# A change to a kernel

A Trainium2 kernel in raw Bass. Each change is traced through the code before it is run; then its result is given, and at the end why.

## The inputs

From the reference program:

~~~python
D_MODEL = 1024
BATCH = 1
SEQ = 256
DEPTH = 2
HEAD_DIM = 64
N_HEADS = D_MODEL // HEAD_DIM
N_HEADS_A = N_HEADS // 2
N_KV_A = N_HEADS_A // 4
N_HEADS_B = N_HEADS - N_HEADS_A
D_FF = 4 * D_MODEL
GRID_W = 64
AXIAL_THETA = 10000.0
ROPE_THETA = 500000.0
ROPE_DIM = HEAD_DIM // 4
BLOCK_Q = 128
DILATED_PATTERNS = ((128, 1), (512, 4), (2048, 16))
NORM_EPS = 1e-6
NEG_INF = -1e30
QA_W = N_HEADS_A * HEAD_DIM
KVA_W = N_KV_A * HEAD_DIM
QB_W = N_HEADS_B * HEAD_DIM
IN_W = QA_W + 2 * KVA_W + 3 * QB_W
MIX_W = QA_W + QB_W
D_A = D_MODEL // 2
HEAD_A = 64
N_HEADS_A_2 = D_A // HEAD_A
LORA_DECAY = 64
LORA_ICLR = 64
LORA_GATE = 128
N_DIR = 2
C_RWKV = 3 * D_A + N_DIR * LORA_DECAY + N_DIR * LORA_ICLR + LORA_GATE
RWKV_SPLITS = [D_A, 2 * D_A, 3 * D_A, 3 * D_A + N_DIR * LORA_DECAY,
               3 * D_A + N_DIR * LORA_DECAY + N_DIR * LORA_ICLR]
DECAY_SCALE = math.exp(-0.5)
GN_EPS = 64e-5
HEAD_B = 64
D_B = D_MODEL // 2
N_HEADS_B_2 = D_B // (2 * HEAD_B)
def setup_inputs(seed=0):
    out = dict(first_inputs(seed))
    for name, value in second_inputs(seed + 1).items():
        if name != "x":
            out[name + "_2"] = value
    return out
def setup_inputs(seed=0):
    import zlib
    import numpy as np
    out = dict(_drawn_inputs(seed))
    spreads = {}
    factors = {'q_norm': 4.014,
     'k_norm': 4.505,
     'out_norm_b': 2.768,
     'norm_ffn1_2': 4.372,
     'ln_x_g_2': 23.565,
     'ln_x_b_2': 21.74,
     'q_gain_2': 8.0,
     'k_gain_2': 8.0,
     'subln_g_2': 15.478,
     'norm_ffn2_2': 5.373}
    for name, (base, spread) in spreads.items():
        noise = np.random.default_rng([zlib.crc32(name.encode()), seed]).standard_normal(out[name].shape)
        drawn = base * np.exp(spread * noise) if base else spread * noise
        out[name] = __import__('jax').numpy.asarray(drawn.astype(out[name].dtype))
    for name, factor in factors.items():
        out[name] = (out[name] * factor).astype(out[name].dtype)
    return out
~~~

## The kernel

This version passes the check below. Parts that the changes do not touch are left out, as marked.

~~~python
from contextlib import ExitStack
import concourse.bass as bass
from concourse import mybir
F32 = mybir.dt.float32
ALU = mybir.AluOpType
ACT = mybir.ActivationFunctionType
AX = mybir.AxisListType
P = 128
S = 256
D = 1024
DT = D // P
NORM_EPS = 1e-6
BANK = 512
SLOT = 4096
class Core:
    def __init__(self, nc, ctx):
        self.nc = nc
        self.psum = ctx.enter_context(nc.psum_tensor("psum", [P, 8, BANK], F32))
        self.slots = [ctx.enter_context(nc.sbuf_tensor(f"weight_slot{s}", [P, SLOT], F32)) for s in range(2)]
        self.xT = ctx.enter_context(nc.sbuf_tensor("xT", [P, DT, S], F32))
        self.hT = ctx.enter_context(nc.sbuf_tensor("hT", [P, DT, S], F32))
        self.scratch = ctx.enter_context(nc.sbuf_tensor("scratch", [P, 2 * DT, S], F32))
        self.sq, self.root = self.scratch[:, 0:DT, :], self.scratch[:, DT:2 * DT, :]
        self.rstd = ctx.enter_context(nc.sbuf_tensor("rstd", [P, S], F32))[:, :]
        self.square_sum = ctx.enter_context(nc.sbuf_tensor("square_sum", [P, S], F32))[:, :]
        self.eps = ctx.enter_context(nc.sbuf_tensor("eps", [P, 4], F32))
        self.used = []
    def sem(self, name):
        s = self.nc.alloc_semaphore(name)
        self.used.append(s)
        return s
# ... lines 32 to 47 left out
def in_pairs(eng, n_chunks, first_slot, chunk, unrolled=0, after=0):
    pairs = n_chunks // 2
    begin, looped = after // 2, max(pairs - unrolled - after // 2, 0)
    def one(c, turn, place):
        chunk(c, turn, (first_slot + place) % 2)
    if looped > 1:
        with eng.Fori(0, looped) as i:
            one(2 * i + 2 * begin, i + begin, 0)
            one(2 * i + 2 * begin + 1, i + begin, 1)
        begin += looped
    for i in range(begin, pairs):
        one(2 * i, i, 0)
        one(2 * i + 1, i, 1)
# ... lines 61 to 67 stand in the diff
        self.landed = [core.sem(f"{name}_landed{s}") for s in range(2)]
# ... lines 69 to 77 stand in the diff
            sp.dma_start(dst, src).then_inc(self.landed[slot], 16)
    def prefetch(self, sp):
# ... lines 80 to 152 stand in the diff
    squared_dve = core.sem(f"{name}_squared_dve")
    summed = core.sem(f"{name}_summed")
    rooted = core.sem(f"{name}_rooted")
    inverted = core.sem(f"{name}_inverted")
    sq, root = core.sq, core.root
    n = len(groups)
    with nc.Block() as block:
        @block.sync
        def _(sp):
            if loads is not None:
                loads(sp)
        @block.gpsimd
        def _(pool):
            if beside is not None:
                beside.pool(pool, 4)
        @block.scalar
        def _(act):
            for g in groups:
                a, b = g[0], g[(len(g) - 1) // 2]
                act.activation(sq[:, a - groups[0][0]:b + 1 - groups[0][0], :], src[:, a:b + 1, :],
                               ACT.Square).then_inc(squared_act, 1)
            if beside is not None:
                beside.act(act, 2)
            for i in range(n):
                act.wait_ge(summed, i + 1)
                act.activation(root[:, i, :], core.psum[:, i, 0:S], ACT.Sqrt, bias=core.eps[:, 0:1],
                               scale=1.0 / width).then_inc(rooted, 1)
            if beside is not None:
                beside.act(act, 2)
        @block.tensor
        def _(pe):
# ... lines 184 to 186 left out
            for i, g in enumerate(groups):
# ... lines 188 to 195 left out
                last.then_inc(summed, 1)
# ... lines 197 to 199 left out
        def _(dve):
            for g in groups:
                if len(g) > 1:
                    a, b = g[(len(g) - 1) // 2 + 1], g[-1]
                    dve.tensor_tensor(sq[:, a - groups[0][0]:b + 1 - groups[0][0], :], src[:, a:b + 1, :],
                                      src[:, a:b + 1, :], ALU.mult).then_inc(squared_dve, 1)
            for i, g in enumerate(groups):
                dve.wait_ge(rooted, i + 1)
                dve.reciprocal(root[:, i, :], root[:, i, :]).then_inc(inverted, 1)
                dve.wait_ge(inverted, i + 1)
                for t in g:
                    dve.scalar_tensor_tensor(dst[:, t, :], src[:, t, :], gains(t), root[:, i, :],
                                             ALU.mult, ALU.mult)
def open_layer(core, name, load_params, gain, first_stream, later=(), at_hand=()):
    nc = core.nc
    landed = core.sem(f"{name}_landed")
    with nc.Block() as block:
        @block.sync
        def _(sp):
            for dst, src in load_params:
                sp.dma_start(dst, src).then_inc(landed, 16)
            first_stream.prefetch(sp)
            for dst, src, sem in later:
                sp.dma_start(dst, src).then_inc(sem, 16)
            sp.wait_ge(landed, 16 * len(load_params))
            for sem, value in at_hand:
                sp.wait_ge(sem, value)
        @block.scalar
        def _(act):
            act.activation(core.sq[:, :, :], core.xT[:], ACT.Square)
        @block.vector
        def _(dve):
            dve.wait_ge(landed, 16 * len(load_params))
            for t in range(DT):
                dve.tensor_scalar(core.hT[:, t, :], core.xT[:, t, :], gain[:, t:t + 1], None, ALU.mult)
def scaled_tiles(core, dst, n_tiles, extra=None):
    def dve_chunk(dve, c, turn, slot, banks, ready, act_done):
        for j in range(n_tiles):
            ready(j)
            last = dve.tensor_tensor(dst[:, bass.ds(c * n_tiles + j, 1), :], banks[j].unsqueeze(1),
                                     core.rstd.unsqueeze(1), ALU.mult)
        if extra is not None:
            extra(dve, c)
        return last
    return dve_chunk
def adding(core, name, n_tiles, scale, gain=None):
    if gain is None:
        def dve_chunk(dve, c, turn, slot, banks, ready, act_done):
            for j in range(n_tiles):
                ready(j)
                at = core.xT[:, bass.ds(c * n_tiles + j, 1), :]
                last = dve.scalar_tensor_tensor(at, banks[j].unsqueeze(1), scale, at, ALU.mult, ALU.add)
            return last
        return {"act_chunk": None, "dve_chunk": dve_chunk}, None
    added = core.sem(f"{name}_added")
    summed = core.sem(f"{name}_squares_summed")
    def opening(dve):
        dve.memset(core.square_sum, 0.0).then_inc(summed, 1)
    def dve_chunk(dve, c, turn, slot, banks, ready, act_done):
        for j in range(n_tiles):
            ready(j)
            at = core.xT[:, bass.ds(c * n_tiles + j, 1), :]
            dve.scalar_tensor_tensor(at, banks[j].unsqueeze(1), scale, at, ALU.mult, ALU.add).then_inc(added, 1)
        for j in range(n_tiles):
            dve.wait_ge(added, c * n_tiles + j + 1)
            last = dve.tensor_scalar(core.hT[:, bass.ds(c * n_tiles + j, 1), :],
                                     core.xT[:, bass.ds(c * n_tiles + j, 1), :],
                                     gain[:, bass.ds(c * n_tiles + j, 1)], None, ALU.mult)
        for j in range(n_tiles):
            dve.wait_ge(act_done, n_tiles * turn + j + 1)
            dve.wait_ge(summed, c * n_tiles + j + 1)
            dve.tensor_tensor(core.square_sum, core.square_sum, core.sq[:, slot * n_tiles + j, :], ALU.add)\
               .then_inc(summed, 1)
        return last
    def act_chunk(act, c, turn, slot, banks, ready, act_done):
        for j in range(n_tiles):
# ... lines 276 to 282 stand in the diff
        return core.slots[s][:, 0:k_tiles * cols].rearrange("p (k n) -> p k n", n=cols)
    def load(c, s):
        return [(slot_view(s), view[layer, :, :, bass.ts(c, cols)])]
    def tiles(s):
        return [[(slot_view(s)[:, k, j * P:(j + 1) * P], src[:, k, :]) for k in range(k_tiles)]
                for j in range(cols // P)]
    return Stream(core, name, n_chunks, load, tiles, act_chunk, dve_chunk, **options)
class Background:
    def __init__(self, core, name, first_slot, n_chunks, load, pieces):
        self.core, self.first_slot, self.load, self.pieces, self.n_chunks = core, first_slot, load, pieces, n_chunks
        self.landed = [core.sem(f"{name}_landed{s}") for s in range(2)]
        self.made, self.copied, self.scaled = (core.sem(f"{name}_{x}") for x in ("made", "copied", "scaled"))
        self.n_loads = len(load(0, 0))
        self.at = {"pe": 0, "act": 0, "pool": 0}
    def issue(self, sp, c, slot):
        for dst, src in self.load(c, slot):
            sp.dma_start(dst, src).then_inc(self.landed[slot], 16)
    def release_slot(self, sp, c):
        sp.wait_ge(self.made, max(i for i, piece in enumerate(self.pieces) if piece[0] == c - 2) + 1)
    def reload(self, sp, c):
        self.release_slot(sp, c)
        self.issue(sp, c, (self.first_slot + c) % 2)
    def pe(self, pe, n):
        for i in range(self.at["pe"], self.at["pe"] + n):
            c, products, _ = self.pieces[i]
            slot = (self.first_slot + c) % 2
            if i == 0 or self.pieces[i - 1][0] != c:
                pe.wait_ge(self.landed[slot], 16 * self.n_loads * (c // 2 + 1))
            if i >= 2:
                pe.wait_ge(self.copied, i - 1)
            products = products(slot)
# ... lines 314 to 323 left out
    def pool(self, pool, n):
        for i in range(self.at["pool"], self.at["pool"] + n):
            out = self.pieces[i][2]
            pool.wait_ge(self.copied, i + 1)
            pool.tensor_tensor(out, out, self.core.rstd, ALU.mult).then_inc(self.scaled, 1)
        self.at["pool"] += n
HD = 64
A_TILES = range(0, 5)
VA_TILE = 5
QB_TILE, KB_TILE, VB_TILE = 6, 10, 14
PROJ_TILES = 18
def window_projection(core, w_in, layer, proj, first_slot):
# ... lines 336 to 338 left out
    def load(c, s):
        first = (QB_TILE + 4 * c) * P
        return [(slot_view(s), view[layer, :, :, first:first + 4 * P])]
    def products(j):
# ... lines 343 to 345 left out
def rope_stage(core, proj, values, k_swapped, cst, beside, next_stream):
# ... lines 347 to 355 left out
    tiles = [(t, "A", t < 4) for t in A_TILES] + [(t, "B", t < KB_TILE) for t in range(QB_TILE, VB_TILE)]
# ... lines 357 to 359 left out
        def _(sp):
            for c in range(2):
                beside.release_slot(sp, 3 + c)
                next_stream.issue(sp, c, (next_stream.first_slot + c) % 2)
# ... lines 364 to 396 left out
        def _(act):
            def store(i):
                act.wait_ge(turned, i + 1)
                act.activation(values[:, :, i * P:(i + 1) * P],
                               core.psum[:, 4 + i % 2, 0:S].rearrange("p (k c) -> p k c", k=2),
                               ACT.Copy).then_inc(stored, 1)
            beside.act(act, 6)
            store(0)
            act.wait_ge(keys_swapped, 1)
            act.activation(k_swapped[:, :], core.psum[:, 5, 0:S], ACT.Copy).then_inc(keys_copied, 1)
            beside.act(act, 2)
            for i in range(1, len(v_tiles)):
                store(i)
# ... lines 410 to 425 left out
        def _(dve):
            for i, (t, kind, is_q) in enumerate(tiles):
                sin = cst[f"sin{kind}{'q' if is_q else 'k'}"]
                dve.wait_ge(swapped, i + 1)
                if i >= 2:
                    dve.wait_ge(rotated, i - 1)
                dve.tensor_tensor(core.root[:, i % 2, :], core.psum[:, i % 4, 0:S], sin, ALU.mult)\
                   .then_inc(by_sin, 1)
                dve.wait_ge(by_sin, i + 1)
                dve.wait_ge(by_cos, i + 1)
                dve.tensor_tensor(proj[:, t, :], proj[:, t, :], core.root[:, i % 2, :], ALU.add)\
                   .then_inc(rotated, 1)
def attention_stage(core, proj, values, k_swapped, yT, cst, work):
# ... lines 439 to 444 left out
    inverted = core.sem("att_inverted")
# ... lines 446 to 467 left out
    def before(h):
        return sum(is_biased(i) for i in range(h + 1))
    with nc.Block() as block:
# ... lines 471 to 529 left out
        def _(dve):
# ... lines 531 to 534 left out
            def peak(h):
# ... lines 536 to 539 left out
                if is_biased(h):
                    dve.tensor_tensor(biased_s[:, h % DEEP, :, :], scores, cst["window"], ALU.add)\
                       .then_inc(biased, 1)
                    dve.wait_ge(biased, before(h))
                    scores = biased_s[:, h % DEEP, :, :]
                dve.tensor_reduce(negmax[:, h % DEEP, :], scores, AX.X, ALU.max, negate=True).then_inc(maxed, 1)
            def normalize(h):
                dve.wait_ge(exped, 2 * (h + 1))
                dve.reciprocal(sums[:, h % DEEP, :], sums[:, h % DEEP, :]).then_inc(inverted, 1)
                dve.wait_ge(inverted, h + 1)
# ... lines 550 to 560 left out
class Pack:
    def __init__(self):
        self.at, self.width = {}, 0
# ... lines 564 to 581 left out
def first_block(core, layers, w):
    nc = core.nc
    ctx = ExitStack()
    with ctx:
        def sb(name, shape):
            return ctx.enter_context(nc.sbuf_tensor(name, shape, F32))
# ... lines 588 to 594 left out
        core.ones = cst["ones"]
        proj = sb("proj", [P, PROJ_TILES, S])
        yT = sb("yT", [P, DT, S])
        uT = sb("uT", [P, 32, S])
# ... lines 599 to 609 left out
            def _(sp):
                sp.dma_start(core.xT[:], w["x"]).then_inc(x_landed, 16)
                sp.dma_start(consts[:], w["first_consts"]).then_inc(start_loads, 16)
                sp.dma_start(final[:], w["final_norm"]).then_inc(start_loads, 16)
                sp.wait_ge(x_landed, 16)
            @block.vector
            def _(dve):
                dve.memset(core.eps[:, 0:1], NORM_EPS)
                dve.memset(core.eps[:, 1:2], GN_EPS)
        share = core.second_consts.shape[1] // layers
        assert share * layers == core.second_consts.shape[1]
        with nc.Fori(0, layers) as layer:
            def relu_scaled(dve, c, turn, slot, banks, ready, act_done):
                for j in range(4):
                    ready(j)
                    if j == 0:
                        dve.wait_ge(squared[slot], turn + 1)
                    last = dve.scalar_tensor_tensor(relu[:, slot, j, :], banks[j], 0.0, core.rstd, ALU.max, ALU.mult)
# ... lines 628 to 630 left out
            def squares(act, c, turn, slot, banks, ready, act_done):
                for j in range(4):
                    if j < 3:
                        act.wait_ge(scaled[slot], 3 * turn + j + 1)
                    else:
                        act.wait_ge(up.evacuated[slot], turn + 2)
                    last = act.activation(uT[:, bass.ds(c * 4 + j, 1), :], relu[:, slot, j, :].unsqueeze(1),
                                          ACT.Square)
                last.then_inc(squared[slot], 1)
            scaled = [core.sem(f"up_scaled{s}") for s in range(2)]
            squared = [core.sem(f"up_squared{s}") for s in range(2)]
            def up_opening(dve):
                for s in range(2):
                    dve.sem_inc(squared[s], 1)
            out_adds, out_opening = adding(core, "out", 2, 1.0, par["norm2"])
            down_adds, _ = adding(core, "down", 1, 1.0)
            project = plain_stream(core, "proj", w["w_in"][:, :, 0:QB_TILE * P], layer, DT, 2, 384, core.hT,
                                   dve_chunk=scaled_tiles(core, proj, 3))
# ... lines 649 to 655 stand in the diff
                         core.second_landed)], [(start_loads, 32)])
            project.run(then=window_project, squares=[core.sq[:, t, :] for t in range(DT)])
            norm_stage(core, "qk_norm", proj, proj,
                       lambda t: par["q_norm" if t < 4 else "k_norm"][:, 0:1],
                       [[t] for t in A_TILES], cst["head_ones"], HD, lambda sp: window_project.reload(sp, 2),
                       window_project)
            rope_stage(core, proj, values, k_swapped, cst, window_project, out)
# ... lines 663 to 671 stand in the diff
        core.close_layer()
        core.release()
F2 = 2816
F2T = F2 // P
G_DIRS = 2
R_TILE, K_TILE, V_TILE, DW_TILE, DA_TILE, DG_TILE = 0, 4, 8, 12, 13, 14
DQ_TILE, DK_TILE, DV_TILE = 15, 19, 23
PT = 27
# ... lines 680 to 684 left out
def second_params():
    p = Pack()
    for name, n in (("norm_ffn1", DT), ("norm_mix", DT), ("norm_ffn2", DT), ("mu", 15), ("w0", 8), ("a0", 8),
# ... lines 688 to 691 left out
def second_consts():
    p = Pack()
    for name, n in (("ident", P), ("ones", P), ("head_ones", P), ("alibi", 4 * 2 * S), ("keep", 2 * 2 * P),
# ... lines 695 to 697 left out
def swiglu_streams(core, name, w_gate_up, w_down, layer, uT, work, gain=None):
    view = w_gate_up.rearrange("l (k p) (b n) -> l p k b n", p=P, b=2)
    gated = core.sem(name + "_gated")
    scaled = core.sem(name + "_scaled")
    def slot_view(s):
        return core.slots[s][:].rearrange("p (k b n) -> p k b n", k=DT, b=2)
    def load(c, s):
        return [(slot_view(s)[:, :, b, :], view[layer, :, :, b, bass.ts(c, 256)]) for b in range(2)]
    def tiles(s):
        return [[(slot_view(s)[:, k, b, j * P:(j + 1) * P], core.hT[:, k, :]) for k in range(DT)]
                for j in range(2) for b in range(2)]
    def act_chunk(act, c, turn, slot, banks, ready, act_done):
        for j in range(2):
            act.wait_ge(scaled, 2 * c + j + 1)
            act.activation(work[:, slot, 2 + j, :], work[:, slot, j, :], ACT.Sigmoid).then_inc(act_done, 1)
    def dve_chunk(dve, c, turn, slot, banks, ready, act_done):
        gate, sigmoid = work[:, slot, 0:2, :], work[:, slot, 2:4, :]
        up = core.sq[:, 2 * slot:2 * slot + 2, :]
        for j in range(2):
            ready(2 * j)
            dve.tensor_tensor(gate[:, j, :], banks[2 * j], core.rstd, ALU.mult).then_inc(scaled, 1)
            ready(2 * j + 1)
            last = dve.tensor_tensor(up[:, j, :], banks[2 * j + 1], core.rstd, ALU.mult)
            if j == 0:
                last.then_inc(gated, 1)
            dve.wait_ge(act_done, 2 * turn + j + 1)
            dve.tensor_tensor(gate[:, j, :], gate[:, j, :], sigmoid[:, j, :], ALU.mult).then_inc(gated, 1)
            dve.wait_ge(gated, 3 * c + 2 + j)
            dve.tensor_tensor(uT[:, bass.ds(c * 2 + j, 1), :], gate[:, j, :].unsqueeze(1),
# ... lines 727 to 733 stand in the diff
    HEADS = 4
    QK_NORM, TURN_V, LAMBDA, HEAD, OUT_NORM = 0, 11, 15, 18, 38
    BEATS = OUT_NORM + 7
    def __init__(self, core, pT, oT, cst, par, b):
        self.core, self.pT, self.oT, self.cst, self.par, self.b = core, pT, oT, cst, par, b
        self.squared = core.sem("diff_squared")
        self.summed = core.sem("diff_summed")
        self.rooted = core.sem("diff_rooted")
        self.inverted = core.sem("diff_inverted")
# ... lines 743 to 772 left out
    def pe(self, pe, k):
        core, b = self.core, self.b
        item = self.norm_item(k, 1)
        if item:
            n, _, _, matrix, _ = item
            pe.wait_ge(self.squared, n + 1)
            if n >= 2:
                pe.wait_ge(self.rooted, n - 1)
            pe.matmul(core.psum[:, 6 + n % 2, 0:S], matrix, core.square_sum, start=True, stop=True)\
              .then_inc(self.summed, 1)
        j = k - self.TURN_V
        if 0 <= j < self.HEADS:
            pe.wait_ge(self.rooted, 8)
# ... lines 786 to 823 left out
    def act(self, act, k):
        core, b = self.core, self.b
        item = self.norm_item(k, 0)
        if item:
            n, src, _, _, _ = item
            if n >= 1:
                act.wait_ge(self.summed, n)
            if n >= 8:
                act.wait_ge(self.stored, 2 * self.HEADS)
            act.activation(core.square_sum, src, ACT.Square).then_inc(self.squared, 1)
        item = self.norm_item(k, 2)
        if item:
            n, _, _, _, width = item
            act.wait_ge(self.summed, n + 1)
            if n >= 2:
                act.wait_ge(self.normed, n - 1)
            act.activation(b["root"][:, n % 2, :], core.psum[:, 6 + n % 2, 0:S], ACT.Sqrt, bias=core.eps[:, 0:1],
                           scale=1.0 / width).then_inc(self.rooted, 1)
# ... lines 842 to 851 left out
        if part == 1:
            for m in range(2):
                act.wait_ge(self.maxed, 2 * j + m + 1)
                for qt in range(2):
                    act.activation(b["probs"][:, m, qt, :], b["probs"][:, m, qt, :], ACT.Exp,
                                   bias=b["negmax"][:, m, qt:qt + 1],
# ... lines 858 to 867 left out
    def dve(self, dve, k):
        core, b, par, lam = self.core, self.b, self.par, self.b["lam"]
        item = self.norm_item(k, 3)
        if item:
            n, src, gain, _, _ = item
            root = b["root"][:, n % 2, :]
            dve.wait_ge(self.rooted, n + 1)
            dve.reciprocal(root, root).then_inc(self.inverted, 1)
            dve.wait_ge(self.inverted, n + 1)
# ... lines 877 to 900 left out
        if part == 2:
# ... lines 902 to 904 left out
            dve.reciprocal(sums[:, :, :], sums[:, :, :]).then_inc(self.sums_ready, 1)
# ... lines 906 to 916 left out
def token_mixer(core, pT, mixed, mu):
    step = core.sem("shift_steps")
    n_steps = [0]
    def mix(dve, part):
        a, b = 5 * part, 5 * part + 5
        def then(ins):
# ... lines 923 to 935 left out
def diff_projection(core, w_in, layer, pT, first_slot):
# ... lines 937 to 939 left out
    def load(c, s):
        first = (DQ_TILE + 4 * c) * P
        return [(slot_view(s), view[layer, :, :, first:first + 4 * P])]
    def products(j):
# ... lines 944 to 946 left out
def scan_inputs_stage(core, pT, b, cst, par, mix, beside):
# ... lines 948 to 963 left out
    with nc.Block() as block:
# ... lines 965 to 992 left out
        def _(sp):
            beside.reload(sp, 2)
        @block.gpsimd
        def _(pool):
            beside.pool(pool, 4)
            pool.wait_ge(scanned, 1)
            pool.tensor_tensor(b["decay"][:, :, :, :], b["sum"][:, :, :, :], b["decay"][:, :, :, :], ALU.subtract)
            beside.pool(pool, 4)
        @block.scalar
        def _(act):
# ... lines 1003 to 1005 left out
            for i, (kind, g, n) in enumerate(items):
                beside.act(act, pieces_at.get(i, 0))
                if i == 16:
                    act.wait_ge(mixed, 2)
                    for n_k in range(4):
                        key, gain = pT[:, K_TILE + n_k, :], par["k_k"][:, n_k:n_k + 1]
                        act.activation(core.sq[:, n_k, :], key, ACT.Square, scale=gain).then_inc(keyed, 1)
                        act.activation(b["kk"][:, n_k, :], key, ACT.Copy, scale=gain).then_inc(keyed, 1)
# ... lines 1014 to 1017 left out
                else:
                    dst, bias = (b["decay"], par["w0"]) if kind == "decay" else (b["rate"], par["a0"])
# ... lines 1020 to 1068 left out
def scan_operands_stage(core, pT, b, cst, beside):
# ... lines 1070 to 1086 left out
    BANKS = 6
    with nc.Block() as block:
        @block.gpsimd
        def _(pool):
            for g in range(2):
                pool.wait_ge(exped, 3 * g + 3)
                pool.tensor_tensor(b["key"][:, g], b["key"][:, g], b["sum"][:, g], ALU.mult).then_inc(keys_fed, 1)
            beside.pool(pool, 4)
# ... lines 1095 to 1150 left out
def chunk_stage(core, b, cst, bufs, diff):
# ... lines 1152 to 1187 left out
    with nc.Block() as block:
        @block.tensor
        def _(pe):
# ... lines 1191 to 1197 left out
            for rnd, (tt, j) in enumerate(rounds):
                for at, name in enumerate(steps):
                    for g in range(2):
# ... lines 1201 to 1221 left out
                        elif name == "turn":
                            for q in range(4):
                                product(b["key"], tt, j, g, q, 3 * g + q % 2)
                            pe.wait_ge(dve_took, count(by_dve, "products", rnd, g))
# ... lines 1226 to 1314 left out
        def _(dve):
            n_steps = [0]
            def then(ins):
# ... lines 1318 to 1356 left out
def state_stage(core, b, cst, par, oT, gates, next_stream):
# ... lines 1358 to 1365 left out
    rooted = core.sem("outputs_rooted")
# ... lines 1367 to 1373 left out
    with nc.Block() as block:
        @block.sync
        def _(sp):
            for c in range(2):
                gates.issue(sp, c, (gates.first_slot + c) % 2)
            for c in range(2, gates.n_chunks):
                gates.reload(sp, c)
            for c in range(2):
                gates.release_slot(sp, gates.n_chunks + c)
                next_stream.issue(sp, c, (next_stream.first_slot + c) % 2)
        @block.gpsimd
        def _(pool):
            gates.pool(pool, N_GATES)
        @block.tensor
        def _(pe):
# ... lines 1389 to 1409 left out
            for turn, (src, first, sem) in enumerate(((y, 2, mean_made), (y2, 4, var_made))):
# ... lines 1411 to 1418 left out
        def _(act):
            gates.act(act, 3)
            act.wait_ge(var_made, 1)
            act.activation(rt, bank4(4), ACT.Sqrt, bias=core.eps[:, 1:2], scale=1.0 / HD).then_inc(rooted, 1)
            gates.act(act, 4)
            for i in range(0, N_GATES, 4):
                if i < N_GATES - 8:
                    gates.act(act, 4)
                elif i < N_GATES - 4:
                    gates.act(act, 1)
                act.wait_ge(gates.scaled, i + 4)
                tiles = b["gates"][i // DT][:, i % DT:i % DT + 4, :]
                act.activation(tiles, tiles, ACT.Sigmoid)
        @block.vector
        def _(dve):
            n_steps = [0]
            def then(ins):
# ... lines 1436 to 1456 left out
            dve.wait_ge(rooted, 1)
# ... lines 1458 to 1464 left out
            dve.tensor_tensor(oT, yc, b["gate"][:, :, :], ALU.mult)
N_GATES = 2 * DT
def gate_products(core, w_in, layer, gates):
# ... lines 1468 to 1470 left out
    def load(c, s):
        first = (PT + 4 * c) * P
        return [(slot_view(s), view[layer, :, :, first:first + 4 * P])]
    def products(j):
        return lambda s: [(slot_view(s)[:, k, j * P:(j + 1) * P], core.hT[:, k, :]) for k in range(DT)]
    return Background(core, "gates", 0, N_GATES // 4, load,
                      [(i // 4, products(i % 4), gates[i // DT][:, i % DT, :]) for i in range(N_GATES)])
def merge_stream(core, layer, w, oaT, obT, gates, mergedT, tmp):
# ... lines 1479 to 1481 left out
    def load(c, s):
        return [(slot_view(s)[:, x], branch[layer, :, x, :, bass.ts(c, 2 * P)]) for x in range(2)]
    def tiles(s):
        return [[(slot_view(s)[:, x, k, j * P:(j + 1) * P], (oaT, obT)[x][:, k, :]) for k in range(4)]
                for j in range(2) for x in range(2)]
    gated = core.sem("merge_gated")
    def dve_chunk(dve, c, turn, slot, banks, ready, act_done):
        for j in range(2):
            for x in range(2):
                ready(2 * j + x)
                dve.tensor_tensor(tmp[:, slot, 2 * j + x, :].unsqueeze(1), banks[2 * j + x].unsqueeze(1),
                                  gates[x][:, bass.ds(c * 2 + j, 1), :], ALU.mult).then_inc(gated, 1)
        for j in range(2):
            dve.wait_ge(gated, 4 * c + 2 * j + 2)
# ... lines 1496 to 1502 stand in the diff
    with ctx:
        def sb(name, shape):
            return ctx.enter_context(nc.sbuf_tensor(name, shape, F32))
        cpack, ppack = second_consts(), second_params()
        consts = core.second_consts
        params = sb("second_parameters", [P, ppack.width])
        lam_work = sb("lam_work", [P, 8])
        cst = {n: cpack.of(consts, n) for n in cpack.at}
        par = {n: ppack.of(params, n) for n in ppack.at}
        core.ones = cst["ones"]
        pT = sb("pT", [P, 28, S])
        hidden = sb("hidden", [P, 24, S])
        def eight(ap):
            return ap.rearrange("p (g n) t -> p g n t", g=2)
        b = {"decay": eight(hidden[:, 0:8, :]), "sum": eight(hidden[:, 8:16, :]), "incl": eight(hidden[:, 16:24, :]),
             "rate": sb("rate", [P, 2, 4, S]), "key": sb("key", [P, 2, 4, S]), "ar": sb("ar", [P, 2, 2, 4, S]),
             "kk": sb("kk", [P, 4, S]), "bonus": sb("bonus", [P, 4, S]), "gate": sb("gate", [P, 4, S])}
# ... lines 1520 to 1557 left out
            def _(sp):
                sp.wait_ge(core.second_landed, 16 * layers)
        with nc.Fori(0, layers) as layer:
            params_landed, lams_landed = core.sem("second_params_rest_landed"), core.sem("lambda_init_landed")
# ... lines 1562 to 1565 left out
            ffn1_up, ffn1_down, ffn1_opening = swiglu_streams(
                core, "ffn1", w["ffn1_in_2"], w["ffn1_out_2"], layer, hidden, work, par["norm_mix"])
            project = plain_stream(core, "proj2", w["w_in_2"][:, :, 0:DQ_TILE * P], layer, DT, 5, 384, core.hT,
                                   dve_chunk=scaled_tiles(core, pT, 3, mix_between),
                                   first_slot=ffn1_down.next_slot, unrolled=2)
            diff_project = diff_projection(core, w["w_in_2"], layer, pT, project.next_slot)
            gates = gate_products(core, w["w_in_2"], layer, b["gates"])
            merge = merge_stream(core, layer, w, oaT, obT, b["gates"], mergedT, work)
            out_adds, out_opening = adding(core, "out2", 2, 1.0, par["norm_ffn2"])
            out = plain_stream(core, "out2", w["w_out_2"], layer, DT, 4, 256, mergedT, **out_adds)
            ffn2_up, ffn2_down, _ = swiglu_streams(
                core, "ffn2", w["ffn2_in_2"], w["ffn2_out_2"], layer, hidden, work)
            open_layer(core, "second_params",
# ... lines 1579 to 1595 stand in the diff
    import numpy as np
    a = np.asarray(a)
    return np.ascontiguousarray(a.reshape(a.shape[:-1] + (-1, P)).swapaxes(-1, -2))
def _first_constants():
    import numpy as np
    pack = first_consts()
    out = np.zeros((P, pack.width), np.float32)
    put = lambda name, a: out.__setitem__((slice(None), slice(*np.cumsum(pack.at[name]))), a)
    p = np.arange(P)
    put("ident", np.eye(P))
    put("ones", 1.0)
# ... lines 1607 to 1620 left out
    for q, scale in (("q", HD ** -0.5), ("k", 1.0)):
# ... lines 1622 to 1627 left out
    bias = np.where(count > 0, np.log(np.maximum(count, 1)), -1e30)
    put("window", bias.reshape(2, P, S).transpose(1, 0, 2).reshape(P, 2 * S))
    return out
def _second_constants():
# ... lines 1632 to 1641 left out
    bias = -slopes[:, None, None] * np.abs(t[:, None] - t[None, :]).astype(np.float32)
# ... lines 1643 to 1684 left out
def build_program(nc, w, out):
    layers = w["w_in"].shape[0]
    with ExitStack() as ctx:
        core = Core(nc, ctx)
        core.second_consts = ctx.enter_context(nc.sbuf_tensor("second_constants", [P, second_consts().width], F32))
        core.second_landed = nc.alloc_semaphore("second_constants_landed")
        first_block(core, layers, w)
        second_block(core, layers, w)
        written = nc.alloc_semaphore("output_written")
        with nc.Block() as block:
            @block.sync
            def _(sp):
                sp.dma_start(out, core.xT[:]).then_inc(written, 16)
                sp.wait_ge(written, 16)
# ... lines 1699 to 1710 left out
~~~

## The check

Each version is built for the chip and then run in the instruction-level simulator with its race detector on. The run must end, and the outputs must be finite and agree with the reference within bounds. A version can fail by a data race, a semaphore race, a deadlock, NaN or inf, wrong values, a read of memory that it has not written, or a refusal by the build. The simulator fills memory that was never written with NaN and refuses most reads of bytes that still belong to an earlier tile. The race detector takes semaphore waits and drains, with what follows from them, as order. Queue order serves between TensorE's matmuls and transposes, except in the row-tile case below; on another engine it does not order a compute instruction's write after an earlier compute instruction's read, whatever the distance. It also counts as data races, when nothing orders them, two engines on one PSUM bank and 32-partition quadrant, reads included; two matmuls from different row tiles of one tiling mode into one bank and quadrant; and two Pool instructions in which different Q7 cores both read or both write the same 16 partitions, the cores being counted from each operand's start partition. A wait on an engine's compute instruction covers its earlier compute instructions. Most reads of SBUF or PSUM bytes last written under another tensor's name are refused, padding included.

## Change 1, to the kernel above

~~~diff
--- before.py
+++ after.py
@@ -61,7 +61,8 @@
     if n_chunks % 2:
         one(n_chunks - 1, pairs, 0)
 class Stream:
-    def __init__(self, core, name, n_chunks, load, tiles, act_chunk, dve_chunk, first_slot=0, unrolled=0):
+    def __init__(self, core, name, n_chunks, load, tiles, act_chunk, dve_chunk, first_slot=0, unrolled=0,
+                 results=None, written=None):
         self.core, self.n_chunks, self.load, self.tiles = core, n_chunks, load, tiles
         self.act_chunk, self.dve_chunk = act_chunk, dve_chunk
         self.first_slot, self.unrolled = first_slot, unrolled
@@ -69,9 +70,10 @@
         self.ready = [core.sem(f"{name}_ready{s}") for s in range(2)]
         self.act_done = [core.sem(f"{name}_act_done{s}") for s in range(2)]
         self.evacuated = [core.sem(f"{name}_evacuated{s}") for s in range(2)]
-        self.name = name
         self.n_tiles = len(tiles(0))
         self.n_loads = len(load(0, 0))
+        self.name = name
+        self.results, self.written = results or self.n_tiles, written
         self.next_slot = (first_slot + n_chunks) % 2
     def issue(self, sp, c, slot):
         for dst, src in self.load(c, slot):
@@ -80,73 +82,110 @@
         for c in range(2):
             self.issue(sp, c, (self.first_slot + c) % 2)
     def banks(self, slot):
-        return [self.core.psum[:, slot * self.n_tiles + j, 0:S] for j in range(self.n_tiles)]
+        return [self.core.psum[:, slot * 4 + j, 0:S] for j in range(self.n_tiles)]
+    def uses(self, slot):
+        return (self.n_chunks + (slot == self.first_slot)) // 2
+    def wait_written(self, eng, slot):
+        eng.wait_ge(self.evacuated[slot], self.uses(slot) + 1)
+        if self.written is not None:
+            self.written(eng, slot, self.uses(slot), slot != self.next_slot)
     def run(self, then=None, squares=None, opening=None, arrived=None):
+        run_streams(self.core, [(self, dict(squares=squares, opening=opening, arrived=arrived))], then)
+    def sync_part(self, sp, then, arrived):
+        def chunk(c, turn, slot):
+            sp.wait_ge(self.ready[slot], self.n_tiles * (turn + 1))
+            self.issue(sp, c, slot)
+        in_pairs(sp, self.n_chunks, self.first_slot, chunk, self.unrolled, after=2)
+        if then is not None:
+            for c in range(2):
+                slot = (then.first_slot + c) % 2
+                sp.wait_ge(self.ready[slot], self.n_tiles * (self.uses(slot) + 1))
+                then.issue(sp, c, slot)
+        if arrived is not None:
+            sp.wait_ge(arrived, 16)
+    def tensor_part(self, pe, before, squares):
         core, n_tiles = self.core, self.n_tiles
-        landed, ready, act_done, evacuated = self.landed, self.ready, self.act_done, self.evacuated
-        second_slot = 1 - self.first_slot
+        for s in range(2):
+            pe.sem_inc(self.ready[s], n_tiles)
+        def sum_squares():
+            for k, sq in enumerate(squares):
+                last = pe.matmul(self.sum_bank, core.ones, sq, start=(k == 0), stop=(k == len(squares) - 1))
+            last.then_inc(self.summed, 1)
+        def chunk(c, turn, slot, late=None):
+            pe.wait_ge(self.landed[slot], 16 * self.n_loads * (turn + 1))
+            pe.wait_ge(self.evacuated[slot], turn + 1)
+            for j, (bank, products) in enumerate(zip(self.banks(slot), self.tiles(slot))):
+                for k, (lhsT, rhs) in enumerate(products):
+                    if late is not None and j == 0 and k == len(products) - late:
+                        before.wait_written(pe, 1 - slot)
+                        if squares is not None:
+                            sum_squares()
+                    last = pe.matmul(bank, lhsT, rhs, start=(k == 0), stop=(k == len(products) - 1))
+                last.then_inc(self.ready[slot], 1)
+        if before is None:
+            if squares is not None:
+                sum_squares()
+            in_pairs(pe, self.n_chunks, self.first_slot, chunk, self.unrolled)
+        else:
+            before.wait_written(pe, self.first_slot)
+            pe.sem_inc(self.evacuated[self.first_slot], 1)
+            chunk(0, 0, self.first_slot, late=before.results)
+            chunk(1, 0, 1 - self.first_slot)
+            in_pairs(pe, self.n_chunks, self.first_slot, chunk, self.unrolled, after=2)
+    def scalar_part(self, act, squares):
+        core = self.core
         if squares is not None:
-            summed, rooted, inverted = (core.sem(f"{self.name}_{x}") for x in ("summed", "rooted", "inverted"))
-        sum_bank = core.psum[:, 7 if second_slot else n_tiles - 1, 0:S]
-        shape = (self.n_chunks, self.first_slot)
-        def uses(slot):
-            return (self.n_chunks + (slot == self.first_slot)) // 2
-        with core.nc.Block() as block:
-            @block.sync
-            def _(sp):
-                def chunk(c, turn, slot):
-                    sp.wait_ge(ready[slot], n_tiles * (turn + 1))
-                    self.issue(sp, c, slot)
-                in_pairs(sp, *shape, chunk, self.unrolled, after=2)
-                if then is not None:
-                    for c in range(2):
-                        slot = (then.first_slot + c) % 2
-                        sp.wait_ge(ready[slot], n_tiles * (uses(slot) + 1))
-                        then.issue(sp, c, slot)
-                if arrived is not None:
-                    sp.wait_ge(arrived, 16)
-            @block.tensor
-            def _(pe):
-                for s in range(2):
-                    pe.sem_inc(ready[s], n_tiles)
-                if squares is not None:
-                    for k, sq in enumerate(squares):
-                        last = pe.matmul(sum_bank, core.ones, sq, start=(k == 0), stop=(k == len(squares) - 1))
-                    last.then_inc(summed, 1)
-                def chunk(c, turn, slot):
-                    pe.wait_ge(landed[slot], 16 * self.n_loads * (turn + 1))
-                    pe.wait_ge(evacuated[slot], turn + 1)
-                    for bank, products in zip(self.banks(slot), self.tiles(slot)):
-                        for k, (lhsT, rhs) in enumerate(products):
-                            last = pe.matmul(bank, lhsT, rhs, start=(k == 0), stop=(k == len(products) - 1))
-                        last.then_inc(ready[slot], 1)
-                in_pairs(pe, *shape, chunk, self.unrolled)
-            @block.scalar
-            def _(act):
-                if squares is not None:
-                    act.wait_ge(summed, 1)
-                    act.activation(core.rstd, sum_bank, ACT.Sqrt, bias=core.eps[:, 0:1], scale=1.0 / D)\
-                       .then_inc(rooted, 1)
-                def chunk(c, turn, slot):
-                    self.act_chunk(act, c, turn, slot, self.banks(slot),
-                                   lambda j: act.wait_ge(ready[slot], n_tiles * (turn + 1) + j + 1), act_done[slot])
-                if self.act_chunk is not None:
-                    in_pairs(act, *shape, chunk, self.unrolled)
-            @block.vector
-            def _(dve):
-                dve.sem_inc(evacuated[self.first_slot], 1)
-                if opening is not None:
-                    opening(dve)
-                if squares is not None:
-                    dve.wait_ge(rooted, 1)
-                    dve.reciprocal(core.rstd, core.rstd).then_inc(inverted, 1)
-                    dve.wait_ge(inverted, 1)
-                dve.sem_inc(evacuated[second_slot], 1)
-                def chunk(c, turn, slot):
-                    self.dve_chunk(dve, c, turn, slot, self.banks(slot),
-                                   lambda j: dve.wait_ge(ready[slot], n_tiles * (turn + 1) + j + 1),
-                                   act_done[slot]).then_inc(evacuated[slot], 1)
-                in_pairs(dve, *shape, chunk, self.unrolled)
+            act.wait_ge(self.summed, 1)
+            act.activation(core.rstd, self.sum_bank, ACT.Sqrt, bias=core.eps[:, 0:1], scale=1.0 / D)\
+               .then_inc(self.rooted, 1)
+        def chunk(c, turn, slot):
+            self.act_chunk(act, c, turn, slot, self.banks(slot),
+                           lambda j: act.wait_ge(self.ready[slot], self.n_tiles * (turn + 1) + j + 1),
+                           self.act_done[slot])
+        if self.act_chunk is not None:
+            in_pairs(act, self.n_chunks, self.first_slot, chunk, self.unrolled)
+    def vector_part(self, dve, before, squares, opening):
+        core = self.core
+        if before is None:
+            dve.sem_inc(self.evacuated[self.first_slot], 1)
+        if opening is not None:
+            opening(dve)
+        if squares is not None:
+            dve.wait_ge(self.rooted, 1)
+            dve.reciprocal(core.rstd, core.rstd).then_inc(self.inverted, 1)
+            dve.wait_ge(self.inverted, 1)
+        dve.sem_inc(self.evacuated[1 - self.first_slot], 1)
+        def chunk(c, turn, slot):
+            self.dve_chunk(dve, c, turn, slot, self.banks(slot),
+                           lambda j: dve.wait_ge(self.ready[slot], self.n_tiles * (turn + 1) + j + 1),
+                           self.act_done[slot]).then_inc(self.evacuated[slot], 1)
+        in_pairs(dve, self.n_chunks, self.first_slot, chunk, self.unrolled)
+def run_streams(core, chain, then=None):
+    streams = [stream for stream, _ in chain]
+    options = [dict(squares=None, opening=None, arrived=None) | given for _, given in chain]
+    before = [None] + streams[:-1]
+    for stream, o in zip(streams, options):
+        stream.sum_bank = core.psum[:, 4 * (1 - stream.first_slot) + 3, 0:S]
+        if o["squares"] is not None:
+            stream.summed, stream.rooted, stream.inverted = (
+                core.sem(f"{stream.name}_{x}") for x in ("summed", "rooted", "inverted"))
+    with core.nc.Block() as block:
+        @block.sync
+        def _(sp):
+            for stream, after, o in zip(streams, streams[1:] + [then], options):
+                stream.sync_part(sp, after, o["arrived"])
+        @block.tensor
+        def _(pe):
+            for stream, older, o in zip(streams, before, options):
+                stream.tensor_part(pe, older, o["squares"])
+        @block.scalar
+        def _(act):
+            for stream, o in zip(streams, options):
+                stream.scalar_part(act, o["squares"])
+        @block.vector
+        def _(dve):
+            for stream, older, o in zip(streams, before, options):
+                stream.vector_part(dve, older, o["squares"], o["opening"])
 def norm_stage(core, name, src, dst, gains, groups, summing, width, loads=None, beside=None):
     nc = core.nc
     squared_act = core.sem(f"{name}_squared_act")
@@ -276,7 +315,10 @@
             act.wait_ge(added, c * n_tiles + j + 1)
             act.activation(core.sq[:, slot * n_tiles + j, :].unsqueeze(1),
                            core.xT[:, bass.ds(c * n_tiles + j, 1), :], ACT.Square).then_inc(act_done, 1)
-    return {"act_chunk": act_chunk, "dve_chunk": dve_chunk}, opening
+    def written(eng, slot, uses, is_last):
+        if is_last:
+            eng.wait_ge(summed, DT + 1)
+    return {"act_chunk": act_chunk, "dve_chunk": dve_chunk, "written": written}, opening
 def plain_stream(core, name, weight, layer, k_tiles, n_chunks, cols, src, act_chunk=None, dve_chunk=None, **options):
     view = weight.rearrange("l (k p) n -> l p k n", p=P)
     def slot_view(s):
@@ -649,7 +691,8 @@
             window_project = window_projection(core, w["w_in"], layer, proj, project.next_slot)
             out = plain_stream(core, "out", w["w_out"], layer, DT, 4, 256, yT, first_slot=1, **out_adds)
             up = plain_stream(core, "up", w["w_mlp_in"], layer, DT, 8, 512, core.hT, squares, relu_scaled,
-                              first_slot=1)
+                              first_slot=1,
+                              written=lambda eng, slot, uses, is_last: eng.wait_ge(squared[slot], uses + 1))
             down = plain_stream(core, "down", w["w_mlp_out"], layer, 32, 8, P, uT, first_slot=1, **down_adds)
             open_layer(core, "first_params", [(params[:], w["first_params"][layer])], par["norm1"], project,
                        [(core.second_consts[:, bass.ts(layer, share)], w["second_consts"][:, bass.ts(layer, share)],
@@ -663,9 +706,9 @@
             attention_stage(core, proj, values, k_swapped, yT, cst, work)
             norm_stage(core, "out_norm", yT, yT, lambda t: par["out_norm"][:, t:t + 1],
                        [range(0, 4), range(4, 8)], cst["ones"], D // 2)
-            out.run(then=up, opening=out_opening)
-            up.run(then=down, squares=[core.square_sum], opening=up_opening)
-            down.run()
+            run_streams(core, [(out, dict(opening=out_opening)),
+                               (up, dict(squares=[core.square_sum], opening=up_opening)),
+                               (down, {})])
             core.close_layer()
         norm_stage(core, "final_norm", core.xT, core.xT, lambda t: final[:, t:t + 1], [range(DT)],
                    cst["ones"], D)
@@ -727,7 +770,7 @@
                               up[:, j, :].unsqueeze(1), ALU.mult)
         return last
     adds, opening = adding(core, name + "_down", 1, 0.5, gain)
-    up = Stream(core, name + "_up", F2 // 256, load, tiles, act_chunk, dve_chunk)
+    up = Stream(core, name + "_up", F2 // 256, load, tiles, act_chunk, dve_chunk, results=2)
     down = plain_stream(core, name + "_down", w_down, layer, F2T, 8, P, uT, first_slot=up.next_slot, **adds)
     return up, down, opening
 class DiffAttention:
@@ -1496,7 +1539,7 @@
             last = dve.tensor_tensor(mergedT[:, bass.ds(c * 2 + j, 1), :], tmp[:, slot, 2 * j, :].unsqueeze(1),
                                      tmp[:, slot, 2 * j + 1, :].unsqueeze(1), ALU.add)
         return last
-    return Stream(core, "merge", DT // 2, load, tiles, None, dve_chunk)
+    return Stream(core, "merge", DT // 2, load, tiles, None, dve_chunk, results=2)
 def second_block(core, layers, w):
     nc = core.nc
     ctx = ExitStack()
@@ -1579,17 +1622,16 @@
                        [(params[:, 0:DT], w["second_params"][layer][:, 0:DT])], par["norm_ffn1"], ffn1_up,
                        [(params[:, DT:], w["second_params"][layer][:, DT:], params_landed),
                         (lams[:], w["lam_consts"][layer], lams_landed)])
-            ffn1_up.run(then=ffn1_down, arrived=params_landed, squares=[core.sq[:, t, :] for t in range(DT)])
-            ffn1_down.run(then=project, arrived=lams_landed, opening=ffn1_opening)
-            project.run(then=diff_project, squares=[core.square_sum])
+            run_streams(core, [
+                (ffn1_up, dict(arrived=params_landed, squares=[core.sq[:, t, :] for t in range(DT)])),
+                (ffn1_down, dict(arrived=lams_landed, opening=ffn1_opening)),
+                (project, dict(squares=[core.square_sum]))], then=diff_project)
             scan_inputs_stage(core, pT, b, cst, par, mix, diff_project)
             scan_operands_stage(core, pT, b, cst, diff_project)
             chunk_stage(core, b, cst, bufs, DiffAttention(core, pT, obT, cst, par, att))
             state_stage(core, b, cst, par, oaT[:, :, :], gates, merge)
-            merge.run(then=out)
-            out.run(then=ffn2_up, opening=out_opening)
-            ffn2_up.run(then=ffn2_down, squares=[core.square_sum])
-            ffn2_down.run()
+            run_streams(core, [(merge, {}), (out, dict(opening=out_opening)),
+                               (ffn2_up, dict(squares=[core.square_sum])), (ffn2_down, {})])
             core.close_layer()
         core.release()
 def _feature_tiles(a):
~~~

### Trace

1. Hunks in order.
- `Stream.__init__`: adds `results` (default `n_tiles`) and `written`.
- `banks`: bank becomes `slot * 4 + j`, was `slot * n_tiles + j`.
- `run` splits into four parts; `run_streams` puts several streams in one Block, so the Block ends between them go. `sum_bank` becomes bank `4 * (1 - first_slot) + 3`. For a follower stream PE calls `before.wait_written` twice and takes over the first `sem_inc` of `evacuated[first_slot]`.
- `adding`: `written` waits `summed >= DT + 1` on the last slot.
- First block: `up` gets `written` on `squared[slot]`; out, up, down are chained.
- swiglu `up` and `merge`: `results=2`.
- Second block: chains ffn1_up, ffn1_down, project and merge, out2, ffn2_up, ffn2_down.

2. Banks. `n_tiles` is at most 4, so slot 0 uses banks 0 to 3, slot 1 banks 4 to 7. `sum_bank` is the last bank of the second slot: 3 for first-block `up` (first_slot 1), 7 for ffn2_up (first_slot 0), 3 for proj2 (ffn1_up has 11 chunks, next_slot 1; ffn1_down first 1, 8 chunks, next 1). `sum_squares` runs after both `wait_written` calls, so the older stream's DVE reads of that bank are covered. Chunk 1 overwrites it only after `evacuated[1 - first_slot] >= 1`, which DVE raises after `wait_ge(self.inverted, 1)`, which follows the Sqrt that read it.

3. Counts. `evacuated[slot]` gets one opening increment plus one per use, so `uses + 1` is the final value: ffn1_up slot 0 has 6 uses, waits 7; slot 1 has 5, waits 6. `is_last = slot != next_slot`: out has 4 chunks from slot 1, last chunk on slot 0, next_slot 1, so the late call `wait_written(pe, 0)` carries the `summed` wait. `summed` is 1 (memset) plus 8 adds = 9 = `DT + 1`, for out (4 x 2) and ffn1_down (8 x 1). `squared[slot]` is 1 + 4 = `uses + 1`. SP's `ready >= n_tiles * (uses + 1)` is unchanged. All values are reachable.

4. Semaphore race on `evacuated[first_slot]`? PE increments it itself, and DVE's increment needs `ready(j)` from chunk 0, which follows PE's wait for 1. Only one increment can meet that wait. DVE's `sem_inc` on the other slot can fire early when `squares` is None, but chunk 1 follows the late `wait_written(1 - slot)` on PE's own queue. No cycle: the older stream's DVE and ACT parts depend on nothing in the follower.

5. Does `late` split the reads correctly? out to up: late = 2, k = 6; hT tiles 6, 7 come from chunk 3, tiles 0 to 5 from chunks up to 2 (slot 1), whose `last` is the `tensor_scalar` into hT; a wait on it covers earlier DVE instructions. up to down: late = 4, k = 28; uT tiles 0 to 27 come from chunks 0 to 6; `squared[1] >= 5` is chunk 6's Square and covers earlier ACT work. ffn1_down to proj2: late = 1, k = 7. merge to out2: late = 2, k = 6; `last` is the write into mergedT for j = 1. All close.

6. swiglu up to down. In `dve_chunk`, `last = dve.tensor_tensor(up[:, j, :], banks[2 * j + 1], core.rstd, ALU.mult)` is assigned in the loop; the later `dve.tensor_tensor(uT[:, bass.ds(c * 2 + j, 1), :], ...` is not assigned, and the hunk context shows `ALU.mult)` then `return last` with no `then_inc`. So `evacuated[slot]` is raised by the j = 1 write of `up`. After it come `wait_ge(act_done, ...)`, the gate multiply, `wait_ge(gated, 3c + 3)` and the uT write for tile 2c + 1, which raises nothing. The swiglu `up` stream is given `results=2` but no `written`.

7. The last trip by hand. ffn1_up chunk 10, slot 0, turn 5, writes uT tiles 20 and 21 (`hidden`). ffn1_down first_slot 1, F2T = 22 products, late = 2, so at k = 20 PE runs `wait_written(pe, 0)`: `evacuated[0] >= 7`, the j = 1 `up` write of chunk 10. That covers tile 20, issued earlier at j = 0. Tile 21 is issued later, behind a wait for the ACT Sigmoid. PE then issues k = 20 and k = 21 with no further wait: `src[:, 21, :]` is read with nothing ordering it after the DVE write. In the old code the Block end between the two `run` calls stood here.

8. The same gap one chunk earlier. `wait_written(pe, 1)` waits `evacuated[1] >= 6`, chunk 9's `up` write; tile 19 is written after it and read at k = 19, before the late wait. That pair is unordered too. The Trainium skill, page "Trainium Architecture — The Big Picture", states that engines run independently and are ordered only through semaphores. ffn2_up to ffn2_down repeats both gaps.

9. Is anything met earlier, in the first-block chain? `square_sum`: memset raises `summed`, adds are chained on `summed`, PE reads after 9. `rstd`: ACT writes it after `self.summed`, which follows the waits on out's DVE work, covering earlier DVE reads. xT in down: DVE writes tile c after `ready`, which follows PE's waits on `squared`, `evacuated`, and earlier `summed >= 9`; that last follows `act_done` for out's Squares that read xT, and `added` covers out's xT writes. `relu` keeps `squared[slot] >= turn + 1`. Where `relu` is allocated is left out. The single `project.run` only changes banks: slot 0 uses 0 to 2, slot 1 uses 4 to 6, sum bank 7. Nothing fails here on the printed lines.

10. Remaining places. ffn1_down's ACT writes `core.sq[:, slot, :]`, which ffn1_up's DVE used as `up` (tiles 0, 1 for slot 0). Its wait on `added` is on a DVE instruction later than those reads, so it is covered. In the merge chain out2's `sq` writes follow `added` likewise; ffn2_up writes `sq` after `rooted`, which follows `summed >= 9`. `work` is shared by merge and ffn2_up, ordered through `ready` and PE's waits. No SBUF is added; semaphore names are the same set. The matmul operands are unchanged in kind.

11. Weighing. The first block's chain closes, counts agree, no deadlock appears. The missing order between DVE's uT writes (tiles 19 and 21) and the matmul reads in ffn1_down exists on every schedule, since no wait follows those writes. Had PE arrived before the write, it would read `hidden` bytes not yet written in layer 0, which could surface as an unwritten read; tile 19 is met first, with a weight wait and 19 matmuls ahead of it against three short instructions, so the write likely lands first and the detector sees the unordered pair. The forecast is a data race on uT in the ffn1 chain.

Verdict before the run: it fails with a data race (chance of passing: 4 in 100).

### Result

The version failed with a data race.

~~~text
RaceCondition: Single-core race (core 0)
READ(hidden) without proper synchronization with prior op WRITE(hidden) which is DVE instruction #519, but this READ is only synchronized with DVE instructions through #517.
Prior Instruction I-2963 : DVE TensorTensor out=[dt.float32@hidden_set:R[DVE_tmp_2970][[6144, 128], [1, 256]]] in=[dt.float32@ar_set+1280:[[4096, 128], [1, 256]], dt.float32@scratch_set+768:[[4096, 128], [1, 256]]] op=AluOpType.mult 
Current Instruction I-2572 :  PE Matmult out=[dt.float32@psum_set+2048:[[4096, 128], [1, 256]]] in=[dt.float32@hidden_set+4864:[[6144, 128], [1, 256]], dt.float32@weight_slot1_set+2432:[[4096, 128], [1, 128]]] start_tensor_calc=False stop_tensor_calc=False tile_size=(128, 128) tile_position=(0, 0) 
~~~

## Trying a fix

Step 8 found it: hidden_set+4864 is tile 19, DVE #519 its uT write, #517 the j = 1 `up` write raising `evacuated[1]`. `last` must be the uT write. SP waits for `params_landed` only after issuing ffn1_down's first loads.

~~~diff
--- before.py
+++ after.py
@@ -97,4 +97,6 @@
             self.issue(sp, c, slot)
         in_pairs(sp, self.n_chunks, self.first_slot, chunk, self.unrolled, after=2)
+        if arrived is not None:
+            sp.wait_ge(arrived, 16)
         if then is not None:
             for c in range(2):
@@ -102,6 +104,4 @@
                 sp.wait_ge(self.ready[slot], self.n_tiles * (self.uses(slot) + 1))
                 then.issue(sp, c, slot)
-        if arrived is not None:
-            sp.wait_ge(arrived, 16)
     def tensor_part(self, pe, before, squares):
         core, n_tiles = self.core, self.n_tiles
@@ -767,5 +767,5 @@
             dve.tensor_tensor(gate[:, j, :], gate[:, j, :], sigmoid[:, j, :], ALU.mult).then_inc(gated, 1)
             dve.wait_ge(gated, 3 * c + 2 + j)
-            dve.tensor_tensor(uT[:, bass.ds(c * 2 + j, 1), :], gate[:, j, :].unsqueeze(1),
+            last = dve.tensor_tensor(uT[:, bass.ds(c * 2 + j, 1), :], gate[:, j, :].unsqueeze(1),
                               up[:, j, :].unsqueeze(1), ALU.mult)
         return last
~~~

`evacuated` now follows tiles 19 and 21 in ffn1 and ffn2; its counts stay. ACT needs only `scaled`, so the later increment closes no cycle. SP now waits for the parameters before loading the follower, whose landed, PE and `ready` chain reaches the DVE read of `gain`. Both DMAs are issued in open_layer, so that wait can be met. The remaining risk is an overlap of buffers in left-out lines. Chance of passing: 82 in 100.

The patched version passed the check.

The run confirms that the patched version passes; it was not run on a chip. The last hunk, which assigns the `uT` write to `last`, cures the fault, in ffn2 too. PE now gets the next use of a slot's banks only after the Sigmoid, the gate multiply and the `uT` write, an overlap given up. No run tested the moved `arrived` wait alone; before the move the loads of ffn1_down's chunks 0 and 1 were issued ahead of the wait. The move holds the follower's first loads behind the parameters. The printed lines show no further place to mend.

## Why change 1 failed

The rule comes from the check's text: a wait on an engine's compute instruction covers it and its earlier compute instructions, not later ones. The kernel before the change also raised `evacuated` early; the Block end between `ffn1_up.run` and `ffn1_down.run` protected it. A chip is exposed too: the Trainium skill, page "Trainium Architecture — The Big Picture", says engines are ordered only by semaphores.

The trace in hindsight. Steps 6 to 8 hold, and step 8 named the reported pair. The result settles step 11's doubt: the detector reported the race, not an unwritten read. The gaps at tile 21 and in ffn2 share the cause and are absent from the patched version. No step weighed where SP's `arrived` wait stands among the follower's loads; the first try moved it, and no run reported a fault there.

To carry over. When stages are merged into one Block and a buffer-free semaphore becomes the next stage's data-ready signal, check, for every chunk function that returns `last`, that the instruction carrying the increment is the last write of the results or is ordered after it, or that a further wait covers that write before the read, as `written` does for `up` in the first block.
